# A change to a kernel

A Trainium2 kernel in raw Bass. Each change is traced through the code before it is run; then its result is given, and at the end why.

## The inputs

From the reference program:

~~~python
D_MODEL = 1024
BATCH = 1
SEQ = 256
DEPTH = 2
N_A = DEPTH // 2
N_B = DEPTH - N_A
S5_GROUP = 16
S5_WIDTH = D_MODEL
S5_GROUPS = S5_WIDTH // S5_GROUP
S5_STATE = 64
HEAD_DIM = 64
N_HEADS = D_MODEL // HEAD_DIM
N_KV_HEADS = 4
Q_PER_KV = N_HEADS // N_KV_HEADS
WINDOW = 128
ATTN_BLOCK = 128
ROPE_THETA = 10000.0
PEER_HEADS = 8
PEER_KEY_DIM = 128
PEER_HALF = PEER_KEY_DIM // 2
PEER_N_KEYS = 128
PEER_N_EXPERTS = PEER_N_KEYS * PEER_N_KEYS
PEER_TOPK = 16
PEER_TOKEN_BLOCK = 128
N_COND = 6 * DEPTH + 4
RMS_EPS = 1e-6
NEG_INF = -1e30
kernel_name = "yoco_s5_swa_sink_peer_adaln"
_drawn_inputs = setup_inputs
def setup_inputs(seed: int = 0) -> dict:
    key = jax.random.key(seed)
    ks = jax.random.split(key, 32)
    f32 = jnp.float32
    B, S, D = BATCH, SEQ, D_MODEL
    def nrm(k, shape, s):
        return jax.random.normal(k, shape, f32) * s
    G, P, C = S5_GROUPS, S5_STATE, S5_GROUP
    n = jnp.arange(P, dtype=f32)
    return {
        "x": nrm(ks[0], (B, S, D), 1.0),
        "c": nrm(ks[1], (B, D), 1.0),
        "positions": jnp.broadcast_to(jnp.arange(S, dtype=jnp.int32)[None, :], (B, S)),
        "w_cond": nrm(ks[2], (D, N_COND * D), 0.5 * D ** -0.5),
        "b_cond": nrm(ks[3], (N_COND * D,), 0.02),
        "norm_mix": 1.0 + nrm(ks[4], (DEPTH, D), 0.02),
        "norm_ffn": 1.0 + nrm(ks[5], (DEPTH, D), 0.02),
        "s5_w_in": nrm(ks[6], (N_A, D, S5_WIDTH), D ** -0.5),
        "s5_a_re": -0.5 + nrm(ks[7], (N_A, G, P), 0.01),
        "s5_a_im": math.pi * n + nrm(ks[8], (N_A, G, P), 0.01),
        "s5_log_dt": jax.random.uniform(ks[9], (N_A, G), f32, math.log(1e-3), math.log(1e-1)),
        "s5_b_re": nrm(ks[10], (N_A, G, P, C), (2 * C) ** -0.5),
        "s5_b_im": nrm(ks[11], (N_A, G, P, C), (2 * C) ** -0.5),
        "s5_c_re": nrm(ks[12], (N_A, G, C, P), P ** -0.5),
        "s5_c_im": nrm(ks[13], (N_A, G, C, P), P ** -0.5),
        "s5_d": nrm(ks[14], (N_A, G, C), 1.0),
        "s5_w_glu": nrm(ks[15], (N_A, S5_WIDTH, S5_WIDTH), S5_WIDTH ** -0.5),
        "s5_b_glu": nrm(ks[16], (N_A, S5_WIDTH), 0.02),
        "s5_w_out": nrm(ks[17], (N_A, S5_WIDTH, D), S5_WIDTH ** -0.5),
        "kv_norm": 1.0 + nrm(ks[18], (D,), 0.02),
        "w_kv": nrm(ks[19], (D, 2 * N_KV_HEADS * HEAD_DIM), D ** -0.5),
        "attn_w_q": nrm(ks[20], (N_B, D, N_HEADS * HEAD_DIM), D ** -0.5),
        "attn_sinks": nrm(ks[21], (N_B, N_HEADS), 0.5),
        "attn_w_o": nrm(ks[22], (N_B, N_HEADS * HEAD_DIM, D), (N_HEADS * HEAD_DIM) ** -0.5),
        "peer_w_q": nrm(ks[23], (DEPTH, D, PEER_HEADS * PEER_KEY_DIM), D ** -0.5),
        "peer_sub_keys": nrm(ks[24], (DEPTH, PEER_HEADS, 2, PEER_N_KEYS, PEER_HALF), PEER_HALF ** -0.5),
        "peer_u": nrm(ks[25], (DEPTH, PEER_N_EXPERTS, D), D ** -0.5),
        "peer_v": nrm(ks[26], (DEPTH, PEER_N_EXPERTS, D), 1.0),
        "final_norm": 1.0 + nrm(ks[27], (D,), 0.02),
    }
def setup_inputs(seed=0):
    import zlib
    import numpy as np
    out = dict(_drawn_inputs(seed))
    spreads = {}
    factors = {'norm_mix': 3.529,
     's5_a_re': 22.349,
     's5_b_glu': 5.266,
     'kv_norm': 7.239,
     'attn_sinks': 64.0,
     'final_norm': 9.979}
    for name, (base, spread) in spreads.items():
        noise = np.random.default_rng([zlib.crc32(name.encode()), seed]).standard_normal(out[name].shape)
        drawn = base * np.exp(spread * noise) if base else spread * noise
        out[name] = jnp.asarray(drawn.astype(out[name].dtype))
    for name, factor in factors.items():
        out[name] = (out[name] * factor).astype(out[name].dtype)
    return out
~~~

## The kernel

This version passes the check below. Parts that the changes do not touch are left out, as marked.

~~~python
from contextlib import ExitStack
import concourse.bass as bass
from concourse import mybir
import numpy as np
F32 = mybir.dt.float32
F32R = mybir.dt.float32r
BF16 = mybir.dt.bfloat16
I32 = mybir.dt.int32
U32 = mybir.dt.uint32
ALU = mybir.AluOpType
ACT = mybir.ActivationFunctionType
AX = mybir.AxisListType
P = 128
D = 1024
KC = D // P
# ... lines 16 to 18 left out
HALF = EB // 2
HEADS = 8
TOPK = 16
PAIRS = 32
SLOTS = 4
STRIDE = 8
TWO_PI = 6.283185307179586
# ... lines 26 to 28 left out
STREAM = [("w_in", 8, 0), ("w_glu", 8, 0), ("w_out", 8, 0),
# ... lines 30 to 40 left out
COND_FIRST = [sum(len(g) for g in COND_GROUPS[:k]) * KC for k in range(len(COND_GROUPS) + 1)]
def positions_in_stream():
    at, n, plain, split = {}, 0, 0, 0
    for name, count, is_split in STREAM:
        at[name] = (n, plain, split)
# ... lines 46 to 48 left out
    return at
AT = positions_in_stream()
class Steps:
    def __init__(self, eng, sem):
        self.eng, self.sem, self.n = eng, sem, 0
# ... lines 54 to 57 left out
        self.eng.wait_ge(self.sem, self.n)
def rounds(eng, n, body):
    body(0, True, False)
# ... lines 61 to 67 stand in the diff
    with ctx:
        def sb(name, shape, dt=F32, c=ctx):
            return c.enter_context(nc.sbuf_tensor(name, shape, dt))
        def sem(name):
            return ctx.enter_context(nc.semaphore(name))
        xT = sb("xT", [P, KC, T])
# ... lines 74 to 76 left out
        iota = sb("iota", [P, P])
        cond = sb("cond", [P, P])
        bcond = sb("bcond", [P, P])
# ... lines 80 to 85 stand in the diff
        ring = sb("ring", [P, SLOTS, KC, P])
        HB = big[:, :].rearrange("p (i t) -> p i t", t=T)
        def area(at, *shape, dt=None):
            n = 1
            for s in shape:
                n *= s
            v = big[:, at:at + n]
            if dt is not None:
                v = v.bitcast(dt)
            if len(shape) == 2:
                return v.rearrange("p (a b) -> p a b", a=shape[0])
            if len(shape) == 3:
                return v.rearrange("p (a b c) -> p a b c", a=shape[0], b=shape[1])
            if len(shape) == 4:
                return v.rearrange("p (a b c d) -> p a b c d", a=shape[0], b=shape[1], c=shape[2])
            return v
        sq = area(0, KC, T)
        std = area(2048, T)
# ... lines 104 to 110 stand in the diff
        bbt = area(20480, KC, 2, P)
        c_re = area(22528, PAIRS, 32)
        c_im = area(23552, PAIRS, 32)
# ... lines 114 to 151 left out
        s_sb = [area(at, 2, 2, T) for at in (27136, 28160, 2560)]
# ... lines 153 to 160 left out
        lam = sb("lam", [P, 3, PAIRS], c=s5_mem)
# ... lines 162 to 164 left out
        sm = sb("sm", [P, 24, PAIRS], c=s5_mem)
# ... lines 166 to 180 left out
        w_hi = sb("w_hi", [P, 2, KC, P], F32R)
        w_lo = sb("w_lo", [P, 2, KC, P], F32R)
# ... lines 183 to 187 left out
        i0T = sb("i0T", [P, T])
        i1T = sb("i1T", [P, T])
        g_rest = sb("g_rest", [P, T])
# ... lines 191 to 196 stand in the diff
        s_disc = sem("s_disc")
        s_bbp = sem("s_bbp")
        s_s5in = sem("s_s5in")
        s_slot = [sem(f"s_slot{i}") for i in range(SLOTS)]
        s_plain = sem("s_plain")
        s_hi = sem("s_hi")
        s_lo = sem("s_lo")
        s_split = sem("s_split")
        s_evac = sem("s_evac")
        s_dve = sem("s_dve")
        s_act = sem("s_act")
        s_ones = sem("s_ones")
        s_silu = sem("s_silu")
        s_c0 = [sem(f"s_c0{i}") for i in range(FIRST_SLOTS)]
        s_cin = [sem(f"s_cin{i}") for i in range(2)]
        s_cdone = sem("s_cdone")
# ... lines 213 to 226 left out
        s_trig0 = sem("s_trig0")
        s_rho = sem("s_rho")
# ... lines 229 to 253 left out
        s_rtev = sem("s_rtev")
# ... lines 255 to 276 left out
        SOURCE = {"w_in": w_in, "w_glu": w_glu, "w_out": w_out, "w_kv": w_kv, "attn_q": attn_wq,
# ... lines 278 to 289 left out
        def vec(n, ch):
            return cond[:, COND_AT[n] * KC + ch:COND_AT[n] * KC + ch + 1]
        def transposed(s):
            return s // 2 * 3 + s % 2
        block = ctx.enter_context(nc.Block())
# ... lines 295 to 305 stand in the diff
            prev = None
            for name, count, is_split in STREAM:
                n0, plain0, split0 = AT[name]
                src = SOURCE[name]
                def load(r, j, freed, by_split):
                    if freed is not None:
                        sp.wait_ge(s_lo if by_split else s_plain, freed)
                    blk = src[r * SLOTS + j] if isinstance(r, int) else \
                        src[bass.ds(r * SLOTS + j, 1)].rearrange("a p n -> p (a n)")
                    sp.dma_start(ring[:, j].rearrange("p a b -> p (a b)"), blk).then_inc(s_slot[j], 16)
# ... lines 316 to 321 left out
                first = split0 if is_split else plain0
                if count // SLOTS > 2:
                    with sp.Fori(1, count // SLOTS) as r:
                        for j in range(SLOTS):
                            load(r, j, r * SLOTS + (first - SLOTS + j + 1), is_split)
                else:
                    for r in range(1, count // SLOTS):
                        for j in range(SLOTS):
                            load(r, j, first + (r - 1) * SLOTS + j + 1, is_split)
                prev = (name, count, is_split)
            sp.wait_ge(s_h, 8 * 6)
            sp.dma_start(out_t, hT).then_inc(s_out, 16)
            sp.wait_ge(s_out, 16)
        @block.gpsimd
        def _(pool):
            nc.gpsimd.memset(ones[:], 1.0).then_inc(s_ones, 1)
            nc.gpsimd.memset(zeros[:], 0.0).then_inc(s_ones, 1)
            nc.gpsimd.memset(eps_sb[:, 0:1], TWO_PI / 4).then_inc(s_ones, 1)
            nc.gpsimd.memset(eps_sb[:, 1:2], MAGIC).then_inc(s_ones, 1)
            pool.wait_ge(s_rho, 3)
            pool.wait_ge(s_tt, 16)
            for i in range(0, PAIRS, 4):
                nc.gpsimd.tensor_tensor(cosT[:, i:i + 4], tt[:].unsqueeze(1).broadcast_to([P, 4, T]),
                                        sm[:, 13, i:i + 4].unsqueeze(2).broadcast_to([P, 4, T]), ALU.mult)\
# ... lines 346 to 348 left out
            crb = sm[:, 19].unsqueeze(2).broadcast_to([P, PAIRS, 32])
            cib = sm[:, 20].unsqueeze(2).broadcast_to([P, PAIRS, 32])
# ... lines 351 to 353 left out
            nc.gpsimd.tensor_tensor(bb_re, bb_re, bbtmp[:], ALU.subtract).then_inc(s_bb, 1)
# ... lines 355 to 368 left out
            def s5_round(ch, first, last):
                for q in range(4):
                    pr = ch * 4 + q
                    if not (last and q == 3):
                        m2_of(pr + 1, (q + 1) % 2, first and q == 0)
                    pool.wait_ge(s_z, pr + 1)
                    if not (first and q < 2):
# ... lines 376 to 382 left out
            for layer in range(2):
                su = AT[f"u{layer}"][2]
                with pool.Fori(0, HALF // SLOTS) as r:
                    for j in range(SLOTS):
                        pool.wait_ge(s_hi, r * SLOTS + (su + j + 1))
                        nc.gpsimd.tensor_tensor(w_lo[:, j % 2], ring[:, j], w_hi[:, j % 2].bitcast(F32),
                                                ALU.subtract).then_inc(s_lo, 1)
# ... lines 390 to 399 left out
                def u2(r, first, last):
                    for j in range(SLOTS):
                        g = r * SLOTS + j
                        gates(base + g, j % 2, g, first and j < 2 and layer == 0)
                rounds(pool, HALF // SLOTS, u2)
                def a_low(v, k):
                    pool.wait_ge(s_ahi, EB * layer + v + 1)
                    src = HB[:, v, :] if isinstance(v, int) else HB[:, bass.ds(v, 1), :].rearrange("p a t -> p (a t)")
                    nc.gpsimd.tensor_tensor(a_lo[:, k], src, a_hi[:, k].bitcast(F32), ALU.subtract)\
                        .then_inc(s_alo, 1)
                gates(base + HALF, 0, 0, False)
                def v1(r, first, last):
# ... lines 412 to 417 left out
                with pool.Fori(0, HALF // SLOTS) as r:
                    for j in range(SLOTS):
                        a_low(r * SLOTS + (HALF + j), j % 2)
# ... lines 421 to 431 stand in the diff
                blk = w_cond[i] if isinstance(i, int) else \
                    w_cond[bass.ds(i, 1)].rearrange("a p n -> p (a n)")
# ... lines 434 to 452 stand in the diff
            def root(k):
                act.wait_ge(s_var, k + 1)
                _, root_k, var_k = NORM_MEM[k]
                nc.scalar.activation(root_k, var_k, ACT.Sqrt).then_inc(s_std, 1)
            def shifts(which, dst, n):
                for ch in range(KC):
                    act.wait_ge(s_hn, 8 * n + ch + 1)
                    nc.scalar.activation(dst[:, ch], dst[:, ch], ACT.Identity, bias=vec(SHIFT[which], ch))\
                        .then_inc(s_h, 1)
            def evacuate(name, m, dst):
                act.wait_ge(s_plain, AT[name][1] + m + 1)
                nc.scalar.copy(dst, bank[m % 2][:, 0:T]).then_inc(s_evac, 1)
            def turns(part):
                for pr in part:
                    nc.scalar.activation(sinT[:, pr], tt[:], ACT.Identity, scale=sm[:, 10, pr:pr + 1],
                                         bias=eps_sb[:, 1:2]).then_inc(s_turns, 1)
            def trig(g):
                act.wait_ge(s_ang, 2 * g + 2)
                part = slice(8 * g, 8 * g + 8)
                nc.scalar.activation(cosT[:, part], sinT[:, part], ACT.Abs).then_inc(s_act, 1)
                act.wait_ge(s_act, 4 + g)
                nc.scalar.activation(cosT[:, part], cosT[:, part], ACT.Sin, scale=-TWO_PI,
                                     bias=eps_sb[:, 0:1]).then_inc(s_trig, 1)
                nc.scalar.activation(sinT[:, part], sinT[:, part], ACT.Sin, scale=TWO_PI).then_inc(s_trig, 1)
            act.wait_ge(s_tt, 16)
            turns(range(0, 8))
            act.wait_ge(s_const, 80)
            for half in range(2):
                nc.scalar.activation(NORM_MEM[0][0][half], xT[:, half * 4:half * 4 + 4], ACT.Square)\
# ... lines 482 to 487 stand in the diff
            trig(0)
            trig(1)
            for ch in range(KC):
# ... lines 491 to 494 left out
            shifts(MIX0, hT, 0)
            trig(3)
            evacuate("w_in", 0, uT[:, 0])
# ... lines 498 to 511 stand in the diff
            act.wait_ge(s_yev, 8)
            nc.scalar.activation(gl[:, KC - 1], yT[:, KC - 1], ACT.Gelu_apprx_tanh).then_inc(s_gl, 1)
            for m in range(8):
                load_cond(2 + m, m % 2)
                act.wait_ge(s_plain, AT["w_glu"][1] + m + 1)
                nc.scalar.activation(sig[:, m], bank[m % 2][:, 0:T], ACT.Sigmoid, bias=bglu[:, m:m + 1])\
                    .then_inc(s_evac, 1)
            def peer(layer):
# ... lines 520 to 522 left out
                for m in range(8):
                    evacuate(f"peer_q{layer}", m, qT[:, m])
# ... lines 525 to 529 left out
                n0, _, s0 = AT[f"u{layer}"]
                def hi(r, j, off):
# ... lines 532 to 534 left out
                    if not (layer == 0 and isinstance(r, int) and r * 4 + j + off < 2):
                        act.wait_ge(s_split, r * 4 + (s0 + j + off - 1))
                    nc.scalar.copy(w_hi[:, jj % 2], ring[:, jj]).then_inc(s_hi, 1)
# ... lines 538 to 540 left out
                def exp_gates(tb):
                    act.wait_ge(s_gsub, 2 * layer + tb + 1)
                    dst = route[tb][:, 2]
                    nc.scalar.activation(dst, dst, ACT.Exp).then_inc(s_gexp, 1)
                def gelu(r, j, half):
                    act.wait_ge(s_split, r * 4 + (s0 + half * HALF + j + 1))
                    row = r * 4 + (half * HALF + j)
# ... lines 548 to 550 left out
                def u_round(half):
                    def body(r, first, last):
                        for j in range(SLOTS):
                            hi(r + half * (HALF // 4), j, 2)
                            gelu(r, j, half)
# ... lines 556 to 579 left out
                def v_round(half, cond_block=None):
                    def body(r, first, last):
                        for j in range(SLOTS):
# ... lines 583 to 587 left out
                            if not final:
# ... lines 589 to 591 left out
                                act.wait_ge(s_alo, r * 4 + (EB * layer + half * HALF + j + 1))
# ... lines 593 to 631 left out
            nc.scalar.activation(rsin, rtmp[:, 0], ACT.Sin).then_inc(s_rtrig, 1)
            nc.scalar.activation(rtmp[:, 1], rtmp[:, 0], ACT.Abs).then_inc(s_act, 1)
            act.wait_ge(s_act, 8)
            nc.scalar.activation(rcos, rtmp[:, 1], ACT.Sin, scale=-1.0, bias=eps_sb[:, 0:1]).then_inc(s_rtrig, 1)
            evacuate("w_kv", 1, kraw[:, 1])
            for m in range(2):
                act.wait_ge(s_plain, AT["w_kv"][1] + 2 + m + 1)
                nc.scalar.copy(vN[:, :, m * P:(m + 1) * P],
                               bank[m % 2][:, 0:T].rearrange("p (a b) -> p a b", a=2)).then_inc(s_evac, 1)
            for i in range(13):
# ... lines 642 to 659 left out
                if 3 <= i < 11:
# ... lines 661 to 669 left out
                    nc.scalar.activation(esink[s % 2], esink[s % 2], ACT.Exp).then_inc(s_p, 1)
# ... lines 671 to 680 left out
        def _(dve):
            v = nc.vector
            st = Steps(dve, s_dve)
            def do(ins):
                st.add(ins)
                st.sync()
            def cond_column(col, blk):
                out = cond[:, col:col + 1] if isinstance(col, int) else cond[:, bass.ds(col, 1)]
                v.scalar_tensor_tensor(blk, blk, 1.0, c_row[:], ALU.mult, ALU.mult, accum_out=out)\
                    .then_inc(s_cdone, 1)
# ... lines 691 to 693 left out
            def cond_bias(group):
                dve.wait_ge(s_cdone, COND_FIRST[group + 1])
                cols = slice(COND_FIRST[group], COND_FIRST[group + 1])
                do(v.tensor_tensor(cond[:, cols], cond[:, cols], bcond[:, cols], ALU.add))
# ... lines 698 to 700 left out
            def stats(k):
                _, root_k, rstd_k = NORM_MEM[k]
                dve.wait_ge(s_ms, k + 1)
                v.tensor_scalar(rstd_k, bank[6][:, 0:T], 1.0 / D, 1e-6, ALU.mult, ALU.add).then_inc(s_var, 1)
                dve.wait_ge(s_std, k + 1)
                do(v.reciprocal(rstd_k, root_k))
            def normalise(which, dst):
                rstd_k = NORM_MEM[0 if which == MIX0 else 1][2]
                for ch in range(KC):
                    v.scalar_tensor_tensor(dst[:, ch], xT[:, ch], gs[:, which, ch:ch + 1], rstd_k,
                                           ALU.mult, ALU.mult).then_inc(s_hn, 1)
            def residual(name, gate, m):
                dve.wait_ge(s_plain, AT[name][1] + m + 1)
                v.scalar_tensor_tensor(xT[:, m], bank[m % 2][:, 0:T], vec(gate, m), xT[:, m],
                                       ALU.mult, ALU.add).then_inc(s_x, 1)
            dve.wait_ge(s_lam, 16)
            dve.wait_ge(s_act, 1)
            a_re, a_im = lam[:, 0], lam[:, 1]
            v.tensor_tensor(sm[:, 1], a_re, sm[:, 0], ALU.mult).then_inc(s_rho, 1)
            theta, th, tl, acc, n, rl, rh = (sm[:, i] for i in range(7, 14))
            t1, t2 = sm[:, 14], sm[:, 15]
            do(v.tensor_tensor(theta, a_im, sm[:, 0], ALU.mult))
            inv = 1.0 / TWO_PI
            i1 = float(np.float32(np.round(inv * 2.0 ** 14) / 2.0 ** 14))
            i2 = float(np.float32(inv - i1))
            do(v.tensor_scalar(t1, theta, 4097.0, None, ALU.mult))
            do(v.tensor_tensor(t2, t1, theta, ALU.subtract))
            do(v.tensor_tensor(th, t1, t2, ALU.subtract))
            do(v.tensor_tensor(tl, theta, th, ALU.subtract))
# ... lines 730 to 735 left out
            do(v.tensor_tensor(th, th, n, ALU.subtract))
            do(v.tensor_tensor(acc, th, tl, ALU.add))
            v.tensor_scalar(sm[:, 3], acc, 0.49999997, -0.49999997, ALU.min, ALU.max).then_inc(s_rho, 1)
            v.tensor_scalar(rh, acc, MAGIC15, -MAGIC15, ALU.add, ALU.add).then_inc(s_rho, 1)
            dve.wait_ge(s_rho, 3)
            do(v.tensor_tensor(rl, th, rh, ALU.subtract))
            do(v.tensor_tensor(rl, rl, tl, ALU.add))
            mag, lre, lim, den, cr, ci = (sm[:, i] for i in (2, 16, 17, 18, 19, 20))
            dve.wait_ge(s_trig0, 2)
            dve.wait_ge(s_act, 2)
            do(v.tensor_tensor(lre, mag, sm[:, 6], ALU.mult))
            st.add(v.tensor_tensor(lim, mag, sm[:, 4], ALU.mult))
# ... lines 748 to 757 left out
            do(v.tensor_tensor(ci, ci, t2, ALU.subtract))
            v.tensor_tensor(cr, cr, den, ALU.mult).then_inc(s_disc, 1)
            v.tensor_tensor(ci, ci, den, ALU.mult).then_inc(s_disc, 1)
            for g in range(0, PAIRS, 4):
# ... lines 762 to 765 left out
                for pr in range(g, g + 4):
                    v.scalar_tensor_tensor(ang[:, pr % 4], sinT[:, pr], -MAGIC, cosT[:, pr], ALU.add,
                                           ALU.subtract).then_inc(s_angc, 1)
                for pr in range(g, g + 4):
                    dve.wait_ge(s_angc, pr + 1)
                    v.scalar_tensor_tensor(sinT[:, pr], tt[:], rl[:, pr:pr + 1], ang[:, pr % 4], ALU.mult,
                                           ALU.subtract).then_inc(s_angd, 1)
# ... lines 773 to 787 stand in the diff
            def bc(table, pr):
                return table[:, bass.ds(pr, 1), :].broadcast_to([P, 2, T]) if not isinstance(pr, int) \
                    else table[:, pr:pr + 1, :].broadcast_to([P, 2, T])
# ... lines 791 to 798 left out
            def y_of(ch, k):
                dve.wait_ge(s_y, ch * 4 + 4)
                chs = slice(ch, ch + 1) if isinstance(ch, int) else bass.ds(ch, 1)
# ... lines 802 to 807 stand in the diff
                for q in range(8):
                    pr = r * 8 + q
                    k = q % 2
                    early = first and q < 2
# ... lines 812 to 816 left out
                    v.tensor_tensor(wz[:, k, 1], m1[:, k, 1], m2[:, k, 0], ALU.subtract).then_inc(s_wz, 1)
                    if not (first and q == 0):
                        p1_of(pr - 1, (q + 1) % 2, first and q < 3)
                    if not (last and q == 7):
                        if not (first and q == 0):
# ... lines 822 to 831 left out
                    if q == 1 and not first:
# ... lines 833 to 835 left out
                if first:
# ... lines 837 to 840 left out
            for m in range(8):
                cond_ring(m, m % 2)
                dve.wait_ge(s_evac, PROJ["w_glu"] + m + 1)
# ... lines 844 to 848 left out
            dve.wait_ge(s_cdone, 24)
            do(v.tensor_tensor(cond[:, 16:24], cond[:, 16:24], bcond[:, 16:24], ALU.add))
            for m in range(8):
                residual("w_out", 2, m)
# ... lines 853 to 855 left out
            dve.wait_ge(s_cdone, 40)
            do(v.tensor_tensor(cond[:, 24:40], cond[:, 24:40], bcond[:, 24:40], ALU.add))
# ... lines 858 to 877 left out
            def peer(layer):
                dve.wait_ge(s_hhi, layer + 1)
                v.tensor_tensor(h_lo[:], hT, h_hi[:].bitcast(F32), ALU.subtract).then_inc(s_hlo, 1)
                for tb in range(TB):
# ... lines 882 to 895 left out
                    for half in range(2):
                        do(v.tensor_tensor(EQ, ab_f[:, half].unsqueeze(3).broadcast_to(full), io, ALU.is_equal))
                        do(v.tensor_tensor(EQ, EQ, ix_f[:, :, half].unsqueeze(2).broadcast_to(full), ALU.mult))
                        do(v.tensor_reduce(route[tb][:, half], EQ, axis=AX.X, op=ALU.add))
                    v.tensor_tensor(route[tb][:, 2], t_top, t_top[:, :, 0:1].broadcast_to([P, HEADS, TOPK]),
                                    ALU.subtract).then_inc(s_gsub, 1)
# ... lines 902 to 904 left out
                    v.tensor_tensor(route[tb][:, 2], route[tb][:, 2],
                                    gsum[:].unsqueeze(2).broadcast_to([P, HEADS, TOPK]), ALU.mult)\
                        .then_inc(s_route, 1)
# ... lines 908 to 913 stand in the diff
                    st.add(v.tensor_copy(i0T[:, cols], bank[6 + tb][:, 0:P]))
                    st.add(v.tensor_copy(i1T[:, cols], bank[6 + tb][:, P:2 * P]))
                    do(v.tensor_copy(g_part[:, 0, cols], bank[6 + tb][:, 2 * P:3 * P]))
                    do(v.tensor_tensor(g_rest[:, cols], bank[6 + tb][:, 2 * P:3 * P], g_part[:, 0, cols],
                                       ALU.subtract))
                    do(v.tensor_copy(g_part[:, 1, cols], g_rest[:, cols]))
                    v.tensor_tensor(g_part[:, 2, cols], g_rest[:, cols], g_part[:, 1, cols],
                                    ALU.subtract).then_inc(s_rtev, 1)
                dve.wait_ge(s_rtev, 2 * layer + 2)
                st.sync()
                base = 2 * HALF * layer
                su = AT[f"u{layer}"][2]
                def one_hots(group, k, g, half, first2):
                    for idx, out, first_key, width, s in ((i0T, eq_a, half * HALF, HALF, s_eqa),
# ... lines 928 to 934 left out
                def low(r, j, off):
                    dve.wait_ge(s_hi, r * 4 + (su + off + j + 1))
                    v.tensor_tensor(w_lo[:, j % 2], ring[:, j], w_hi[:, j % 2].bitcast(F32), ALU.subtract)\
                        .then_inc(s_lo, 1)
                def apply_gates(group, k, g, half):
                    if isinstance(g, int) and g == 0:
                        dve.wait_ge(s_evac, e_u + (half + 1) * HALF)
                    dve.wait_ge(s_gmm, group + 1)
                    rows = HB[:, half * HALF:half * HALF + HALF, :]
# ... lines 944 to 947 left out
                def both(half, cond_block=None):
                    def body(r, first, last):
                        for j in range(SLOTS):
# ... lines 951 to 957 stand in the diff
                            elif half == 0:
                                one_hots(base + HALF, 0, 0, 1, False)
                            if not (first and j == 0):
                                apply_gates(base + half * HALF + g - 1, (j + 1) % 2, g - 1, half)
                            elif half == 1:
                                pass
                            if last and j == 3:
                                apply_gates(base + half * HALF + g, j % 2, g, half)
# ... lines 966 to 969 left out
                def last_half(cond_block):
                    def body(r):
                        for j in range(SLOTS):
                            low(r, j, 3 * HALF)
# ... lines 974 to 977 left out
                if layer == 0:
# ... lines 979 to 986 left out
                    for group in (2, 3, 4):
                        cond_bias(group)
# ... lines 989 to 991 left out
                else:
# ... lines 993 to 997 left out
                    cond_bias(5)
                    scales(FINAL)
                st.sync()
                dve.wait_ge(s_split, su + 2 * EB)
                for ch in range(KC):
                    v.scalar_tensor_tensor(xT[:, ch], bank[2 + ch // 2][:, (ch % 2) * T:(ch % 2) * T + T],
                                           vec(6 * layer + 5, ch), xT[:, ch], ALU.mult, ALU.add).then_inc(s_x, 1)
# ... lines 1005 to 1013 left out
            c2 = float(np.float32(round((TWO_PI - c1) * 2.0 ** 21) / 2.0 ** 21))
            c3 = float(np.float32(TWO_PI - c1 - c2))
# ... lines 1016 to 1032 left out
            def masked(s):
# ... lines 1034 to 1049 left out
                v.tensor_tensor(esink[k], sinks[:, kv], rowm[k], ALU.subtract).then_inc(s_sm, 1)
# ... lines 1051 to 1077 left out
        def _(pe):
            mm = nc.tensor.matmul
            def arrived(name, m):
                n = AT[name][0] + m
                pe.wait_ge(s_slot[n % 4], 16 * (n // 4 + 1))
            def project(name, src):
                for m in range(8):
# ... lines 1085 to 1088 left out
                    for kc in range(KC):
                        last = mm(bank[m % 2][:, 0:T], ring[:, m % 4, kc], src[:, kc], start=kc == 0,
                                  stop=kc == KC - 1)
                    last.then_inc(s_plain, 1)
            def sum_squares(k, ch):
                pe.wait_ge(s_sq, ch // 4 + 1 if k == 0 else 2 + 8 * (k - 1) + ch + 1)
                src = NORM_MEM[0][0][ch // 4][:, ch % 4] if k == 0 else sq[:, ch]
                last = mm(bank[6][:, 0:T], ones[:], src, start=ch == 0, stop=ch == KC - 1)
# ... lines 1097 to 1104 stand in the diff
                    pe.wait_ge(s_bbev, ch - 1)
                for i, b in enumerate((bb_re, bb_im)):
                    last = nc.tensor.transpose(bank[4 + ch % 2][:, i * P:i * P + P],
                                               b[:, 4 * ch:4 * ch + 4].rearrange("p a b -> p (a b)"), ident[:])
                last.then_inc(s_bbt, 1)
            def w_in_part(m, part):
                if part == 0:
                    arrived("w_in", m)
                    if m >= 2:
                        pe.wait_ge(s_evac, m - 1)
                for kc in (2 * part, 2 * part + 1):
                    if m == 0:
                        pe.wait_ge(s_h, kc + 1)
                    last = mm(bank[m % 2][:, 0:T], ring[:, m % 4, kc], hT[:, kc], start=kc == 0,
                              stop=kc == KC - 1)
# ... lines 1120 to 1126 left out
            def bu_of(pr):
# ... lines 1128 to 1133 left out
                for i in range(2):
                    last = mm(bank[2 + q][:, i * T:i * T + T], bbt[rows, ch, i], uT[rows, ch], start=True,
# ... lines 1136 to 1139 left out
            for ch in range(KC):
                for q in range(4):
# ... lines 1142 to 1152 left out
                    mm(out, c_re[:, pr], p1[:, k, 0], start=True, stop=False)
                    mm(out, c_nre[:, pr], p2[:, k, 1], start=False, stop=False)
                    mm(out, c_im[:, pr], p1[:, k, 1], start=False, stop=False)
                    mm(out, c_im[:, pr], p2[:, k, 0], start=False, stop=True).then_inc(s_y, 1)
            pe.wait_ge(s_gl, KC)
            project("w_glu", gl)
            pe.wait_ge(s_y2, 8)
            def project_x(name, src, x0, k):
                for m in range(8):
# ... lines 1162 to 1164 left out
                    for kc in range(KC):
                        last = mm(bank[m % 2][:, 0:T], ring[:, m % 4, kc], src[:, kc], start=kc == 0,
                                  stop=kc == KC - 1)
# ... lines 1168 to 1171 left out
            project_x("w_out", y2, 0, 1)
            def peer(layer):
                n0, _, s0 = AT[f"u{layer}"]
                name = f"peer_q{layer}"
                for m in range(8):
# ... lines 1177 to 1179 left out
                    for kc in range(KC):
                        if m == 0:
                            pe.wait_ge(s_h, 8 * (1 + 3 * layer) + kc + 1)
                        last = mm(bank[m % 2][:, 0:T], ring[:, m % 4, kc], hT[:, kc], start=kc == 0,
                                  stop=kc == KC - 1)
# ... lines 1185 to 1188 left out
                for tb in range(TB):
                    for h in range(HEADS):
                        if tb == 1 and h % 2 == 0:
                            pe.wait_ge(s_scev, 8 * layer + h // 2 + 1)
                        last = mm(bank[2 + h // 2][:, (h % 2) * T:(h % 2) * T + T],
# ... lines 1194 to 1197 left out
                def u_block(r, j, half):
                    b = r * STRIDE + (s0 + half * HALF + j)
                    pe.wait_ge(s_hi, b + 1)
                    pe.wait_ge(s_evac, r * STRIDE + (e0 + half * HALF + j - 1))
                    out, k = bank[j % 2][:, 0:T], j % 2
                    for kc in range(KC):
                        mm(out, w_hi[:, k, kc], h_hi[:, kc], start=kc == 0, stop=False)
                        mm(out, w_hi[:, k, kc], h_lo[:, kc], start=False, stop=False)
                    pe.wait_ge(s_lo, b + 1)
                    for kc in range(KC):
                        last = mm(out, w_lo[:, k, kc], h_hi[:, kc], start=False, stop=kc == KC - 1)
                    last.then_inc(s_split, 1)
                def gate_group(group, j, first2):
# ... lines 1211 to 1215 left out
                    for t in range(4):
                        out = bank[6 + k][:, t * HALF:t * HALF + HALF]
                        for part in range(3):
                            last = mm(out, one_b[:, k, t], one_g[:, k, part, t], start=part == 0,
# ... lines 1220 to 1224 left out
                for tb in range(TB):
                    pe.wait_ge(s_route, 2 * layer + tb + 1)
                    for i in range(3):
# ... lines 1228 to 1234 stand in the diff
                        u_block(r, j, 1)
                        gate_group(base + r * STRIDE + j, j, layer == 0 and first and j < 2)
                rounds(pe, HALF // STRIDE, u2)
                for b in range(4):
                    mm(bank[2 + b][:, :], zeros[:], ring0[:, 0:512], start=True, stop=False)
                def v_block(r, j, half, final):
                    b = r * STRIDE + (s0 + EB + half * HALF + j)
                    a = r * STRIDE + (EB * layer + half * HALF + j)
                    k = j % 2
                    pe.wait_ge(s_hi, b + 1)
                    pe.wait_ge(s_ahi, a + 1)
                    pe.wait_ge(s_alo, a + 1)
                    for ch in range(KC):
                        out = bank[2 + ch // 2][:, (ch % 2) * T:(ch % 2) * T + T]
                        mm(out, w_hi[:, k, ch], a_hi[:, k], start=False, stop=False)
                        mm(out, w_hi[:, k, ch], a_lo[:, k], start=False, stop=False)
                    pe.wait_ge(s_lo, b + 1)
                    for ch in range(KC):
                        out = bank[2 + ch // 2][:, (ch % 2) * T:(ch % 2) * T + T]
                        last = mm(out, w_lo[:, k, ch], a_hi[:, k], start=False, stop=final and ch % 2 == 1)
                    last.then_inc(s_split, 1)
                def v1(r, first, last):
# ... lines 1257 to 1260 left out
                def v2(r, first, last):
# ... lines 1262 to 1265 left out
            ring0 = xT[:, 0:2].rearrange("p a b -> p (a b)")
# ... lines 1267 to 1270 left out
            def rotate(m):
# ... lines 1272 to 1277 left out
                mm(bank[4][:, 0:T], rot, src, start=True, stop=True).then_inc(s_rmm, 1)
            for m in range(4):
# ... lines 1280 to 1282 left out
                for kc in range(KC):
                    if m == 0:
                        pe.wait_ge(s_h, 16 + kc + 1)
                    if m < 2:
                        last = mm(bank[m % 2][:, 0:T], ring[:, m, kc], hkv[:, kc], start=kc == 0,
                                  stop=kc == KC - 1)
                if m >= 2:
                    for tb in range(TB):
                        for kc in range(KC):
                            last = mm(bank[m % 2][:, tb * P:tb * P + P], hkv[:, kc, tb * P:tb * P + P],
                                      ring[:, m, kc], start=kc == 0, stop=kc == KC - 1)
# ... lines 1294 to 1297 left out
            for i in range(13):
                if i < 8:
                    arrived("attn_q", i)
                    pe.wait_ge(s_evac, e0 + 4 + i - 1)
                    for kc in range(KC):
                        last = mm(bank[i % 2][:, 0:T], ring[:, i % 4, kc], hT[:, kc], start=kc == 0,
                                  stop=kc == KC - 1)
# ... lines 1305 to 1307 left out
                if 3 <= i < 11:
# ... lines 1309 to 1316 left out
                    for r in range(2):
                        rows = slice(64 * r, 64 * r + 64)
                        for mh in range(2):
                            c0 = mh * T + (P if tb == 0 else 0)
                            last = mm(bank[2 + r][:, c0:mh * T + T], qrot[rows, 2 * kv + mh, tb * P:tb * P + P],
                                      kdup[rows, kv, keys], start=True, stop=True)
                    last.then_inc(s_s, 1)
                if i >= 5:
# ... lines 1325 to 1340 left out
                    for r in range(2):
                        for kb in kbs:
                            vb = kb if tb == 1 else 0
                            last = mm(bank[5][64 * r:64 * r + 64, 0:T], vN[:, vb, kv * 64:kv * 64 + 64],
                                      pT[s % 2][:, kb, 2 * r:2 * r + 2].rearrange("p a b -> p (a b)"),
                                      start=kb == kbs[0], stop=kb == kbs[-1])
                    last.then_inc(s_o, 1)
            pe.wait_ge(s_oev, 8)
            project_x("w_o", oT, 16, 3)
# ... lines 1350 to 1356 stand in the diff
            s5_b_re, s5_b_im, s5_c_re, s5_c_im, s5_d, s5_w_glu, s5_b_glu, s5_w_out, kv_norm, w_kv, attn_w_q,
            attn_sinks, attn_w_o, peer_w_q, peer_sub_keys, peer_u, peer_v, final_norm):
    f = np.float32
    def blocks(w):
        n = w.shape[-1] // P
        return np.ascontiguousarray(w.reshape(KC, P, n, P).transpose(2, 1, 0, 3)).reshape(n, P, D)
    def cols(v):
        return np.ascontiguousarray(v.reshape(-1, P).T)
    def pair(a):
        return a.reshape(PAIRS, 2, 64).transpose(1, 2, 0).reshape(P, PAIRS)
    def pad(a):
        out = np.zeros((2, 64, PAIRS, 2, 16), f)
        a = a.reshape(PAIRS, 2, 64, 16)
        for g in range(2):
            out[g, :, :, g, :] = a[:, g].transpose(1, 0, 2)
        return out.reshape(P, PAIRS, 32)
    keys = np.zeros((2, 2, 64, HEADS, 2, P), f)
    for half in range(2):
        keys[:, half, :, :, half, :] = peer_sub_keys[:, :, half].transpose(0, 3, 1, 2)
    qi = np.arange(P)[:, None]
    kj = np.arange(P)[None, :]
    masks = np.concatenate([np.where(kj > qi, 0.0, NEG), np.where(kj <= qi, 0.0, NEG)], axis=1).astype(f)
    rot = np.zeros((P, P), f)
# ... lines 1380 to 1383 left out
    inv_freq = (f(10000.0) ** (-np.arange(0, 64, 2, dtype=f) / f(64))).astype(f)
    order = list(COND_AT)
    cond_rows = w_cond.T.reshape(16, KC, P, D)[order].reshape(P, P, D)
# ... lines 1387 to 1392 stand in the diff
                                                                 norm_ffn[1], final_norm)], axis=1)),
# ... lines 1394 to 1400 stand in the diff
        "s5_b": np.ascontiguousarray(np.stack([pad(s5_b_re[0]), pad(s5_b_im[0])], axis=1)),
        "s5_c": np.ascontiguousarray(np.stack([pad(s5_c_re[0].transpose(0, 2, 1)),
                                               pad(s5_c_im[0].transpose(0, 2, 1))], axis=1)),
        "s5_d": cols(s5_d[0].reshape(-1)), "b_glu": cols(s5_b_glu[0]),
        "peer_wq": np.stack([blocks(peer_w_q[i]) for i in range(2)]),
        "keys_d": keys.reshape(2, P, HEADS, 2 * P),
        "u_tab": np.ascontiguousarray(peer_u.reshape(2, EB, P, KC, P).transpose(0, 1, 4, 3, 2)).reshape(2, EB, P, D),
        "v_tab": peer_v.reshape(2, EB, P, D),
        "w_kv": blocks(w_kv), "attn_wq": blocks(attn_w_q[0]), "w_o": blocks(attn_w_o[0]),
        "sinks_d": np.ascontiguousarray(np.broadcast_to(
            attn_sinks[0].reshape(4, 2, 2).transpose(0, 2, 1).reshape(1, 4, 4), (P, 4, 4))),
        "pos_d": np.ascontiguousarray(np.broadcast_to(positions[0][None, :], (P, T))),
        "masks_d": masks, "rot_d": rot,
        "freq_d": np.ascontiguousarray(np.tile(inv_freq, 4)[:, None]),
    }
def kernel(**inputs):
    import concourse.bacc as bacc
    from concourse.bass_utils import run_bass_kernel_spmd
    arrays = lay_out(**{k: np.asarray(a) for k, a in inputs.items()})
    nc = bacc.Bacc("TRN2", target_bir_lowering=False, num_devices=1, dynamic_dma_scratch_size=1024)
    args = [nc.dram_tensor(n, arrays[n].shape, mybir.dt.from_np(arrays[n].dtype), kind="ExternalInput").ap()
            for n in _INS]
    out = nc.dram_tensor("out_t", (P, KC, T), F32, kind="ExternalOutput").ap()
    build(nc, *args, out)
    r = run_bass_kernel_spmd(nc, [arrays], core_ids=[0])
    got = r.results[0]["out_t"]
    return np.ascontiguousarray(got.transpose(2, 1, 0).reshape(1, T, D))
~~~

## The check

Each version is built for the chip and then run in the instruction-level simulator with its race detector on. The run must end, and the outputs must be finite and agree with the reference within bounds. A version can fail by a data race, a semaphore race, a deadlock, NaN or inf, wrong values, a read of memory that it has not written, or a refusal by the build. The simulator fills memory that was never written with NaN and refuses most reads of bytes that still belong to an earlier tile.

## Change 1, to the kernel above

~~~diff
--- before.py
+++ after.py
@@ -61,7 +61,7 @@
     with eng.Fori(1, n - 1) as r:
         body(r, False, False)
     body(n - 1, False, True)
-def build(nc, x_t, c_row_d, b_cond, norms, ident_d, iota_d, time_d, w_cond0, w_cond, w_in, w_glu, w_out,
+def build(nc, x_t, c_col_d, c_row_d, b_cond, norms, ident_d, iota_d, time_d, w_cond0, w_cond, w_in, w_glu, w_out,
           s5_lam, s5_b, s5_c, s5_d, b_glu, peer_wq, keys_d, u_tab, v_tab,
           w_kv, attn_wq, w_o, sinks_d, pos_d, masks_d, rot_d, freq_d, out_t):
     ctx = ExitStack()
@@ -80,6 +80,7 @@
         norm_sb = sb("norm_sb", [P, 6, KC])
         gs = sb("gs", [P, 6, KC])
         c_row = sb("c_row", [P, D])
+        c_col = sb("c_col", [P, KC])
         cring = sb("cring", [P, 2, D])
         eps_sb = sb("eps_sb", [P, 2])
         big = sb("big", [P, EB * T])
@@ -104,7 +105,7 @@
         rstd = area(2304, T)
         hT = area(16384, KC, T)
         FIRST_SLOTS = 6
-        cond0 = [area(at, D) for at in (16384, 17408, 18432, 19456, 29696, 30720)]
+        cond0 = [area(at, KC, P) for at in (16384, 17408, 18432, 19456, 29696, 30720)]
         cosT = area(0, PAIRS, T)
         sinT = area(8192, PAIRS, T)
         uT = area(18432, KC, T)
@@ -191,6 +192,7 @@
         g_part = sb("g_part", [P, 3, T], BF16)
         bank = [ctx.enter_context(nc.psum_tensor(f"bank{i}", [P, 512], F32)) for i in range(8)]
         s_const = sem("s_const")
+        s_ccol = sem("s_ccol")
         s_crow = sem("s_crow")
         s_lam = sem("s_lam")
         s_tt = sem("s_tt")
@@ -295,11 +297,10 @@
         @block.sync
         def _(sp):
             sp.dma_start(lam[:], s5_lam).then_inc(s_lam, 16)
-            sp.dma_start(c_row[:], c_row_d).then_inc(s_crow, 16)
+            sp.dma_start(c_col[:], c_col_d).then_inc(s_ccol, 16)
+            sp.dma_start(xT[:], x_t).then_inc(s_const, 16)
             for i in range(16):
                 k = i % FIRST_SLOTS
-                if i == 2:
-                    sp.dma_start(xT[:], x_t).then_inc(s_const, 16)
                 if i >= FIRST_SLOTS:
                     sp.wait_ge(s_cdone, i - FIRST_SLOTS + 1)
                 sp.dma_start(cond0[k], w_cond0[i]).then_inc(s_c0[k], 16)
@@ -421,11 +422,25 @@
         @block.scalar
         def _(act):
             act.dma_start(tt[:], time_d).then_inc(s_tt, 16)
+            act.wait_ge(s_lam, 16)
+            nc.scalar.activation(sm[:, 0], lam[:, 2], ACT.Exp).then_inc(s_act, 1)
+            act.wait_ge(s_rho, 1)
+            nc.scalar.activation(sm[:, 2], sm[:, 1], ACT.Exp).then_inc(s_act, 1)
+            act.wait_ge(s_ccol, 16)
+            nc.scalar.activation(c_col[:], c_col[:], ACT.Silu).then_inc(s_silu, 1)
+            act.wait_ge(s_ones, 4)
+            act.wait_ge(s_rho, 2)
+            nc.scalar.activation(sm[:, 4], sm[:, 3], ACT.Sin, scale=TWO_PI).then_inc(s_trig0, 1)
+            nc.scalar.activation(sm[:, 5], sm[:, 3], ACT.Abs).then_inc(s_act, 1)
+            act.wait_ge(s_act, 3)
+            nc.scalar.activation(sm[:, 6], sm[:, 5], ACT.Sin, scale=-TWO_PI, bias=eps_sb[:, 0:1])\
+                .then_inc(s_trig0, 1)
             for dst, src in ((bcond[:], b_cond), (norm_sb[:], norms), (ident[:], ident_d), (iota[:], iota_d)):
                 act.dma_start(dst, src).then_inc(s_const, 16)
             for dst, src in ((b_re, s5_b[:, 0]), (b_im, s5_b[:, 1]), (c_re, s5_c[:, 0]), (c_im, s5_c[:, 1]),
                              (dcol[:], s5_d), (bglu[:], b_glu)):
                 act.dma_start(dst, src).then_inc(s_s5in, 16)
+            act.dma_start(c_row[:], c_row_d).then_inc(s_crow, 16)
             def load_cond(i, k):
                 if not (isinstance(i, int) and i < 2):
                     act.wait_ge(s_cdone, i + (16 - 1))
@@ -434,19 +449,6 @@
                 act.dma_start(cring[:, k], blk).then_inc(s_cin[k], 16)
             load_cond(0, 0)
             load_cond(1, 1)
-            act.wait_ge(s_lam, 16)
-            nc.scalar.activation(sm[:, 0], lam[:, 2], ACT.Exp).then_inc(s_act, 1)
-            act.wait_ge(s_rho, 1)
-            nc.scalar.activation(sm[:, 2], sm[:, 1], ACT.Exp).then_inc(s_act, 1)
-            act.wait_ge(s_crow, 16)
-            nc.scalar.activation(c_row[:], c_row[:], ACT.Silu).then_inc(s_silu, 1)
-            act.wait_ge(s_ones, 4)
-            act.wait_ge(s_rho, 2)
-            nc.scalar.activation(sm[:, 4], sm[:, 3], ACT.Sin, scale=TWO_PI).then_inc(s_trig0, 1)
-            nc.scalar.activation(sm[:, 5], sm[:, 3], ACT.Abs).then_inc(s_act, 1)
-            act.wait_ge(s_act, 3)
-            nc.scalar.activation(sm[:, 6], sm[:, 5], ACT.Sin, scale=-TWO_PI, bias=eps_sb[:, 0:1])\
-                .then_inc(s_trig0, 1)
             def square(k, ch):
                 act.wait_ge(s_x, 8 * (k - 1) + ch + 1)
                 nc.scalar.activation(sq[:, ch], xT[:, ch], ACT.Square).then_inc(s_sq, 1)
@@ -482,6 +484,8 @@
                     .then_inc(s_sq, 1)
             turns(range(8, PAIRS))
             root(0)
+            act.wait_ge(s_crow, 16)
+            nc.scalar.activation(c_row[:], c_row[:], ACT.Silu).then_inc(s_silu, 1)
             act.wait_ge(s_s5in, 96)
             nc.scalar.mul(c_nre, c_re, -1.0).then_inc(s_cneg, 1)
             nc.scalar.mul(c_im, c_im, -1.0).then_inc(s_cneg, 1)
@@ -498,14 +502,14 @@
             for ch in range(KC):
                 for q in range(4):
                     pr = ch * 4 + q
+                    if q == 3 and ch < KC - 1:
+                        evacuate("w_in", ch + 1, uT[:, ch + 1])
                     act.wait_ge(s_bu, pr + 1)
                     if pr >= 2:
                         act.wait_ge(s_m1, pr - 1)
                         act.wait_ge(s_m2, pr - 1)
                     nc.scalar.copy(bu[:, q % 2].rearrange("p a b -> p (a b)"), bank[2 + q][:, :])\
                         .then_inc(s_buev, 1)
-                if ch < KC - 1:
-                    evacuate("w_in", ch + 1, uT[:, ch + 1])
                 if ch >= 1:
                     act.wait_ge(s_yev, ch)
                     nc.scalar.activation(gl[:, ch - 1], yT[:, ch - 1], ACT.Gelu_apprx_tanh).then_inc(s_gl, 1)
@@ -773,15 +777,11 @@
                 dve.wait_ge(s_angd, g + 4)
                 part = sinT[:, g:g + 4]
                 v.tensor_scalar(part, part, 0.49999997, -0.49999997, ALU.min, ALU.max).then_inc(s_ang, 1)
-                if g == 0:
-                    dve.wait_ge(s_silu, 1)
-                for i in range(g // 2, g // 2 + 2):
-                    dve.wait_ge(s_c0[i % FIRST_SLOTS], 16 * (i // FIRST_SLOTS + 1))
-                    cond_column(i, cond0[i % FIRST_SLOTS])
                 if g == 8:
                     stats(0)
             dve.wait_ge(s_const, 80)
-            cond_bias(0)
+            dve.wait_ge(s_cdone, 16)
+            do(v.tensor_tensor(cond[:, 0:16], bank[7][:, 0:16], bcond[:, 0:16], ALU.add))
             scales(MIX0)
             st.sync()
             normalise(MIX0, hT)
@@ -802,6 +802,7 @@
                 flat = "p a t -> p (a t)"
                 v.scalar_tensor_tensor(yT[:, chs].rearrange(flat), uT[:, chs].rearrange(flat), dcol[:, chs],
                                        bank[6 + k][:, 0:T], ALU.mult, ALU.add).then_inc(s_yev, 1)
+            dve.wait_ge(s_silu, 2)
             dve.wait_ge(s_trig, 6)
             m1_of(0, 0)
             def s5_round(r, first, last):
@@ -908,6 +909,9 @@
                 with dve.Fori(0, 7) as r:
                     for k in range(2):
                         cond_ring(r * 2 + (COND_U[layer] + k), k)
+                dve.wait_ge(s_split, AT[f"u{layer}"][2] + HALF)
+                dve.wait_ge(s_hi, AT[f"u{layer}"][2] + HALF + 1)
+                v.tensor_tensor(w_lo[:, 0], ring[:, 0], w_hi[:, 0].bitcast(F32), ALU.subtract).then_inc(s_lo, 1)
                 for tb in range(TB):
                     dve.wait_ge(s_rt, 2 * layer + tb + 1)
                     cols = slice(tb * P, tb * P + P)
@@ -951,7 +955,8 @@
                             if cond_block is not None and j >= 2:
                                 cond_ring(r * 2 + (cond_block + j - 2), j - 2)
                             g = r * SLOTS + j
-                            low(r, j, HALF * (1 + half))
+                            if not (half == 0 and first and j == 0):
+                                low(r, j, HALF * (1 + half))
                             if not (last and j == 3):
                                 one_hots(base + half * HALF + g + 1, (j + 1) % 2, g + 1, half,
                                          layer == 0 and half == 0 and first and j == 0)
@@ -1097,8 +1102,19 @@
                 if ch == KC - 1:
                     last.then_inc(s_ms, 1)
             pe.wait_ge(s_ones, 2)
+            def first_column(i):
+                pe.wait_ge(s_c0[i % FIRST_SLOTS], 16 * (i // FIRST_SLOTS + 1))
+                for kc in range(KC):
+                    last = mm(bank[7][:, i:i + 1], cond0[i % FIRST_SLOTS][:, kc], c_col[:, kc:kc + 1],
+                              start=kc == 0, stop=kc == KC - 1)
+                last.then_inc(s_cdone, 1)
+            pe.wait_ge(s_silu, 1)
+            for i in range(8):
+                first_column(i)
             for ch in range(KC):
                 sum_squares(0, ch)
+            for i in range(8, 16):
+                first_column(i)
             pe.wait_ge(s_bb, 2)
             for ch in range(KC):
                 if ch >= 2:
@@ -1228,7 +1244,6 @@
                         last = nc.tensor.transpose(bank[6 + tb][:, i * P:i * P + P],
                                                    route[tb][:, i].rearrange("p a b -> p (a b)"), ident[:])
                     last.then_inc(s_rt, 1)
-                pe.wait_ge(s_rtev, 2 * layer + 2)
                 base = 2 * HALF * layer
                 def u2(r, first, last):
                     for j in range(STRIDE):
@@ -1350,7 +1365,7 @@
             peer(1)
             for ch in range(KC):
                 sum_squares(4, ch)
-_INS = ["x_t", "c_row_d", "b_cond", "norms", "ident_d", "iota_d", "time_d", "w_cond0", "w_cond", "w_in", "w_glu", "w_out",
+_INS = ["x_t", "c_col_d", "c_row_d", "b_cond", "norms", "ident_d", "iota_d", "time_d", "w_cond0", "w_cond", "w_in", "w_glu", "w_out",
         "s5_lam", "s5_b", "s5_c", "s5_d", "b_glu", "peer_wq", "keys_d", "u_tab", "v_tab", "w_kv", "attn_wq",
         "w_o", "sinks_d", "pos_d", "masks_d", "rot_d", "freq_d"]
 def lay_out(x, c, positions, w_cond, b_cond, norm_mix, norm_ffn, s5_w_in, s5_a_re, s5_a_im, s5_log_dt,
@@ -1387,6 +1402,7 @@
     log_dt = np.broadcast_to(s5_log_dt[0][:, None], (64, 64))
     return {
         "x_t": np.ascontiguousarray(x[0].T.reshape(KC, P, T).transpose(1, 0, 2)),
+        "c_col_d": cols(c[0]),
         "c_row_d": np.ascontiguousarray(np.broadcast_to(c[0], (P, D))),
         "b_cond": np.ascontiguousarray(cols(b_cond).reshape(P, 16, KC)[:, order].reshape(P, P)),
         "norms": np.ascontiguousarray(np.stack([cols(v) for v in (norm_mix[0], norm_ffn[0], kv_norm, norm_mix[1],
@@ -1394,7 +1410,7 @@
         "ident_d": np.eye(P, dtype=f),
         "iota_d": np.ascontiguousarray(np.broadcast_to(np.arange(P, dtype=f), (P, P))),
         "time_d": np.ascontiguousarray(np.broadcast_to(np.arange(T, dtype=f), (P, T))),
-        "w_cond0": np.ascontiguousarray(cond_rows[0:16]),
+        "w_cond0": np.ascontiguousarray(cond_rows[0:16].reshape(16, P, KC, P).transpose(0, 3, 2, 1)),
         "w_cond": np.ascontiguousarray(cond_rows[16:]), "w_in": blocks(s5_w_in[0]), "w_glu": blocks(s5_w_glu[0]),
         "w_out": blocks(s5_w_out[0]),
         "s5_lam": np.ascontiguousarray(np.stack([pair(s5_a_re[0]), pair(s5_a_im[0]), pair(log_dt)], axis=1)),
~~~

### Trace

1. The hunks in diff order.
   - `build` gains `c_col_d`, with an SBUF tensor `c_col` [P, 8] and a semaphore `s_ccol`.
   - `cond0` becomes six [P, KC, P] views at the same offsets.
   - SP loads `c_col`, then `xT`, then the 16 blocks; `c_row` moves to the ACT queue.
   - ACT runs its small S5 activations before its DMA issues, that of `tt` apart; Silu of `c_col` is among them and Silu of `c_row` comes after `root(0)`.
   - ACT's `evacuate("w_in", ch + 1, ...)` moves ahead of the q = 3 copy of `bu`.
   - DVE loses the 16 `cond_column` calls and adds `bank[7][:, 0:16]` to `bcond`; it waits `s_silu` 2 before S5.
   - DVE's first `low` of the second U half moves before the routing evacuation.
   - PE gains `first_column` (bank 7, `s_cdone`) and loses a wait on `s_rtev`.
   - `lay_out` gains `c_col_d` and permutes `w_cond0`.

2. Does the matrix product give the old column? Row block i is [p, d]. After `.reshape(16, P, KC, P).transpose(0, 3, 2, 1)` entry [i, kp, kc, p] is the weight of input kc*128+kp for output p. `cols(c[0])` puts input kc*128+kp at [kp, kc]. TensorE computes lhsT.T @ rhs, so the eight chunks sum to the full dot product in column i. The operands are SBUF fp32, 128 by 128 and 128 by 1, with a [128, 1] fp32 output in one bank. Shapes and values match.

3. Does `start` for column i damage column i-1? The Trainium skill's PSUM page says the first matmul of a group clears the bits of the whole bank but not the data. Groups run one after another on PE, and column 0 is complete before column 1 starts. Data in columns 0 to 14 survives to the read, so the clear is harmless.

4. Slot traffic: block 0 uses slot 0 and brings `s_c0[0]` to 16. Block 6 waits `s_cdone` >= 1, reuses slot 0 and brings it to 32; PE waits `16 * (6 // 6 + 1)` = 32. Block 15 uses slot 3, waits `s_cdone` >= 10, and PE waits 48. Each increment sits on the last matmul of its column, and MATMULs complete in program order, so a slot is overwritten only after its read.

5. Do two engines now mix increments on `s_cdone`? PE gives 1 to 16. DVE waits 16 before `cond_bias`' replacement, and the printed `cond_ring` calls come later in DVE order. ACT's `load_cond(2, 0)` waits 17, which only the first DVE column can reach. No count is ambiguous.

6. Memory reuse: `hT` at 16384 overlaps slots 0 and 1, `uT` at 18432 overlaps slots 2 and 3. `normalise(MIX0, hT)` follows `dve.wait_ge(s_cdone, 16)`, and `uT` is filled from products of `hT`. Bank 7 is next written by the y groups, whose inputs come after the same DVE add through `hT` and `uT`. Every printed overlap is covered.

7. Start-up cycle? ACT needs `s_lam`, `s_rho` 1, `s_ccol`, `s_rho` 2; DVE produces `s_rho` from `lam` and ACT's first Exp, and gpsimd gives `s_ones`. Neither needs a later ACT DMA. PE's columns 0 to 7 need `s_silu` 1 and SP. `sum_squares(0, ch)` needs `s_sq`, which ACT issues after `s_const` 80: xT plus four ACT loads, 5*16 = 80. `stats(0)` at g = 8 needs `s_ms`, given before columns 8 to 15, and `root(0)` follows the remaining turns. `s_act` is still 1, 2, 3 in order, so `trig` waiting 4 + g keeps its meaning.

8. `c_row`: its DMA raises `s_crow` to 16, ACT then applies Silu as the second `s_silu`, and DVE waits 2 before the S5 columns use it. `c_col` has only that one DMA writer before its in-place Silu. Both new names are written before use; SBUF grows by 32 bytes a partition.

9. The ACT move can tighten a cycle. At ch = 0, q = 3, ACT now waits for `s_plain` of w_in block 1 before copying `bu` of pair 3. On gpsimd, q = 2 issues `m2_of(3)` before the work behind `s_z` of pair 2, so y of pair 2 seems to need that copy. PE must therefore finish w_in block 1 before blocking on y of pair 2. The placing of the `w_in_part` and `bu_of` calls is in left-out PE lines.
   - If `bu_of` runs two pairs ahead, `bu_of(4)` at q = 2 already needs `uT[1]`, so block 1 is done by then and no cycle forms.
   - If the fourth part is placed at q = 3 behind y of pair 2, all would stop.
   The printed lines decide neither; the destination `uT[:, ch + 1]` and the bank parity are unchanged. At ch = 7 no evacuation is made. This stays a residual risk of deadlock.

10. The early `low`: with HALF = 64, block 64 uses ring slot 0, `w_hi[:, 0]` and `w_lo[:, 0]`. DVE waits `s_split` >= su + 64, so every first-half product has read `w_lo`. Those products waited for gpsimd's 64 increments of `s_lo`, so DVE's is number 65 without ambiguity. `s_hi` >= su + 65 shows the split is written. ACT makes block 64 at r = 15, j = 2 (62 + 2), needing of `s_split` only su + 63. The loop skips the call exactly at `half == 0 and first and j == 0`, so each block gets one increment.

11. The lost `s_rtev` wait: could a gate product enter bank 6 or 7 during DVE's routing copies? PE's first work is now `u_block(0, 0, 1)` on bank 0, needing `s_lo` su + 65, given before those copies. `gate_group` then writes bank 6 + k from `one_b` and `one_g`. DVE's printed one-hots follow `dve.wait_ge(s_rtev, 2 * layer + 2)`, and gate factors derive from `g_part`, whose last piece raises `s_rtev`. The group's operand waits are left out, but its operands cannot exist earlier, so the order is carried by data. A second layer's count is 4 and works alike.

12. Weighing: the column product, its slots, bank 7 and the early `low` all close on printed waits. The riskiest new access is the DVE read of bank 7, closed by `dve.wait_ge(s_cdone, 16)`. The unresolved place is the w_in evacuation, where a deadlock is possible but not shown. The forecast is a pass, with that deadlock as the main alternative.

Verdict before the run: it passes the check (chance of passing: 73 in 100).

### Result

The version passed the check.

## Why change 1 passed

A near version failed with a semaphore race:

~~~text
SemaphoreRace: DVE (I-4619) increments semaphore 114:s_lo from 64 to 65 and is not ordered after SP (I-14130)'s wait for it >= 64, which can be met by Pool (I-673) (incremented it to 64) and also by this update: on hardware the wait may pass after either.
~~~

From that version to this one:

~~~diff
--- before.py
+++ after.py
@@ -910,4 +910,5 @@
                     for k in range(2):
                         cond_ring(r * 2 + (COND_U[layer] + k), k)
+                dve.wait_ge(s_split, AT[f"u{layer}"][2] + HALF)
                 dve.wait_ge(s_hi, AT[f"u{layer}"][2] + HALF + 1)
                 v.tensor_tensor(w_lo[:, 0], ring[:, 0], w_hi[:, 0].bitcast(F32), ALU.subtract).then_inc(s_lo, 1)
~~~

The easiest place to break was the hoisted `low` of block 64, because `s_lo` changes owner there. In layer 0, gpsimd gives increments 1 to 64 and DVE gives number 65.

Without `dve.wait_ge(s_split, AT[f"u{layer}"][2] + HALF)`, the only guard is `s_hi` >= 65. ACT's copy of block 64 waits only for `s_split` >= 63, so it shows that PE finished blocks 0 to 62. Pool may still be subtracting block 63. DVE's update could then land at 63 and itself make 64.

SP's wait for 64 is the one in `load` for block 67 (r = 16, j = 3), which refills ring slot 3. It could pass while Pool still reads block 63 from that slot. PE's own wait for 64 before block 63's low products could be met early too. The message names the SP wait, Pool's 64 and DVE's 64 to 65.

The added line closes it. `s_split` reaches 64 only after PE's `pe.wait_ge(s_lo, b + 1)` with b = 63, hence after Pool's 64th increment. DVE's update then finds 64 already reached, so it cannot be what meets SP's wait. The rule is that an increment which a wait did not count, and by which it could also be met, must be ordered after that wait or after the increments that it counted; the message reports one ordered after neither.

The loop's skip at `half == 0 and first and j == 0` keeps block 64 to one increment.

The trace in hindsight. Step 10 decided it: "Those products waited for gpsimd's 64 increments of `s_lo`, so DVE's is number 65 without ambiguity" is the ordering that the near version lacks. It did not name SP's wait for 64, but the argument covers that wait. Step 9 left a possible deadlock resting on left-out PE lines; the pass settles that the simulated run does not stop there. Step 11 rested partly on the unprinted operand waits of `gate_group`; the pass shows no race reported there in the simulator. Neither is settled for the chip.

To carry over. When one engine's increment of a counting semaphore shared with another engine is moved ahead of its old place, check that it is ordered after the previous owner's last increment, or after each wait that it could otherwise help to meet, since a wait on an earlier stage (`s_hi` here) may show neither.
